# A change to a kernel

A Trainium2 kernel in raw Bass. Each change is traced through the code before it is run; then its result is given, and at the end why.

## The inputs

From the reference program:

~~~python
D_MODEL = 1024
BATCH = 1
SEQ = 512
DEPTH = 2
CHUNK = 64
GDN_HEADS = 8
GDN_DK = 128
GDN_DV = 128
GDN_CONV = 4
GDN_QK = GDN_HEADS * GDN_DK
GDN_V = GDN_HEADS * GDN_DV
GDN_IN = 2 * GDN_QK + 2 * GDN_V + 2 * GDN_HEADS
GDN_DT_MIN = 1e-3
GDN_DT_MAX = 1e-1
S5_GROUP = 16
S5_GROUPS = D_MODEL // S5_GROUP
S5_STATE = 64
S5_DT_MIN = 1e-3
S5_DT_MAX = 1e-1
D_FF = 11 * D_MODEL // 4
N_EXPERTS = 8
TOP_K = 2
D_FF_EXPERT = D_FF // 2
N_EVEN = (DEPTH + 1) // 2
N_ODD = DEPTH // 2
ALPHA = (2 * DEPTH) ** 0.25
BETA_INIT = (8 * DEPTH) ** -0.25
LN_EPS = 1e-5
NORM_EPS = 1e-6
HEAD_DIM = 64
A_HEADS = 6
A_NOPE = 64
A_ROPE = 32
A_V = 64
Q_LORA = 768
KV_LORA = 256
ROPE_THETA = 10000.0
B_HEADS = 6
DILATED_PATTERNS = ((128, 1), (512, 4), (2048, 16))
C_HEADS = 4
IDX_HEADS = 8
IDX_DIM = 64
TOPK_MAX = 256
Q_BLOCK = 128
A_WIDTH = A_HEADS * A_V
B_WIDTH = B_HEADS * HEAD_DIM
C_WIDTH = C_HEADS * HEAD_DIM
MIX_WIDTH = A_WIDTH + B_WIDTH + C_WIDTH
N_ALIBI = B_HEADS + C_HEADS
def setup_inputs(seed=0):
    out = dict(first_inputs(seed))
    for name, value in second_inputs(seed + 1).items():
        if name != "x":
            out[name + "_2"] = value
    return out
def setup_inputs(seed=0):
    import zlib
    import numpy as np
    out = dict(_drawn_inputs(seed))
    spreads = {}
    factors = {'gdn_norm_g': 6.693,
     's5_lam_re': 8.0,
     's5_lam_im': 3.652,
     's5_log_dt': 3.563,
     's5_b_re': 4.418,
     's5_b_im': 4.339,
     's5_c_re': 4.316,
     's5_c_im': 4.614,
     'moe_b_router': 8.0,
     'b_ada_2': 6.07,
     'q_norm_g_2': 8.0,
     'kv_norm_g_2': 8.0,
     'w_uk_2': 2.756}
    for name, (base, spread) in spreads.items():
        noise = np.random.default_rng([zlib.crc32(name.encode()), seed]).standard_normal(out[name].shape)
        drawn = base * np.exp(spread * noise) if base else spread * noise
        out[name] = jnp.asarray(drawn.astype(out[name].dtype))
    for name, factor in factors.items():
        out[name] = (out[name] * factor).astype(out[name].dtype)
    return out
~~~

## The kernel

This version passes the check below. Parts that the changes do not touch are left out, as marked.

~~~python
from contextlib import ExitStack
import numpy as np
import concourse.bass as bass
from concourse import mybir
F32 = mybir.dt.float32
F32R = mybir.dt.float32r
ALU = mybir.AluOpType
ACT = mybir.ActivationFunctionType
AX_X = mybir.AxisListType.X
P = 128
D = 1024
KD = D // P
S = 512
NT = S // P
BANK = 512
# ... lines 16 to 27 left out
EXPERTS = 8
ALL = slice(None)
RING = 4
RING_COLS = 2080
UP_COLS = 256
class Weights:
    def __init__(self, ring, ring_r, loaded, used):
        self.ring, self.ring_r, self.loaded, self.used = ring, ring_r, loaded, used
# ... lines 36 to 87 left out
    def sbuf(self, name, shape, ctx=None):
        return (ctx or self.ctx).enter_context(self.nc.sbuf_tensor(name, shape, F32))
class Stage:
    def __init__(self, prog, name):
        self.prog, self.name = prog, name
        self.loads, self.after = None, None
# ... lines 94 to 101 left out
    def counter(self, name):
        self.taken.append(self.free.pop(0))
        return self.taken[-1]
    def sync(self, f):
        self.loads = f
# ... lines 107 to 118 left out
        self.prog.dirty, self.prog.turn = self.taken, 1 - self.prog.turn
# ... lines 120 to 127 left out
def keep_busy(prog, bank, n):
    for _ in range(n):
        prog.nc.tensor.matmul(prog.ps[:, bank, 0:3 * P], prog.ident, prog.cst, start=True, stop=True)
# ... lines 131 to 147 left out
    def split_hi(self, act, j, only=slice(None)):
# ... lines 149 to 157 left out
    def split_lo(self, dve, j, only=slice(None)):
# ... lines 159 to 175 left out
def three_pass(nc, out, left, right, first, last, leave=None):
# ... lines 177 to 182 left out
def hi_slots(prog, own, name):
    return own.enter_context(prog.nc.sbuf_tensor(name, [P, 2, RING_COLS], F32R))[:, :, :]
# ... lines 185 to 188 left out
        for dst, src in pairs:
            sp.dma_start(dst, src).then_inc(landed, 16)
        sp.wait_ge(landed, 16 * len(pairs))
def project(prog, name, srcs, groups, hi=None, meanwhile=()):
    nc, W, ps = prog.nc, prog.weights, prog.ps
# ... lines 194 to 203 left out
        act_copied = st.counter("act_copied")
        dve_copied = st.counter("dve_copied")
# ... lines 206 to 255 left out
            def copy_out(i, g):
                if by_act[i]:
                    act.wait_ge(product, i + 1)
                    nc.scalar.activation(g[5], result(i), g[6] or ACT.Copy).then_inc(act_copied, 1)
# ... lines 260 to 262 left out
            def copy_out(i, g):
                if not by_act[i]:
                    dve.wait_ge(product, i + 1)
                    nc.vector.tensor_copy(g[5], result(i)).then_inc(dve_copied, 1)
            in_turn(lambda j: tiles.split_lo(dve, j), copy_out)
def first_stage(prog, inp, small):
    nc, ps, W = prog.nc, prog.ps, prog.weights
    x_rows = inp["x"][0].rearrange("(t p) n -> t p n", p=P)
    def bank(t, h):
        return ps[:, 2 * t + h, :].rearrange("p (k n) -> p k n", n=P)
    def features(x, t, h):
        return x[:, 4 * h:4 * h + 4, t * P:(t + 1) * P]
    with Stage(prog, "setup") as st:
        cst_landed, small_landed = st.counter("cst_landed"), st.counter("small_landed")
        x_landed = [st.counter(f"x_landed_{t}") for t in range(NT)]
        turned, hi_done = st.counter("turned"), st.counter("hi_done")
# ... lines 279 to 314 left out
def transpose_stage(prog, name, jobs, pool_side=None):
    nc, ps, ident = prog.nc, prog.ps, prog.ident
    with Stage(prog, name) as st:
        if pool_side:
            st.gpsimd(pool_side)
        turned = st.counter("turned")
        act_copied = st.counter("act_copied")
        dve_copied = st.counter("dve_copied")
# ... lines 323 to 335 left out
        def _(act):
            for i in range(0, len(jobs), 2):
                act.wait_ge(turned, i + 1)
                nc.scalar.activation(jobs[i][1], fit(jobs[i][1], out(i)), ACT.Copy).then_inc(act_copied, 1)
        @st.vector
        def _(dve):
            for i in range(1, len(jobs), 2):
                dve.wait_ge(turned, i + 1)
                nc.vector.tensor_copy(jobs[i][1], fit(jobs[i][1], out(i))).then_inc(dve_copied, 1)
def half_tiles(w):
    return [w[q * 4 * P:(q + 1) * 4 * P, h * BANK:(h + 1) * BANK].rearrange("(k p) n -> p k n", p=P)
            for h in range(2) for q in range(KD // 4)]
# ... lines 348 to 361 stand in the diff
        stats = prog.sbuf(name + "_stats", [P, NT, 12], own)
        mv = prog.sbuf(name + "_mv", [P, NT, 2], own)
        var, sd, rs = (prog.sbuf(name + n, [P, NT], own) for n in ("_var", "_sd", "_rs"))
        with Stage(prog, name) as st:
            turned, x_hi_done, x_lo_done = st.counter("turned"), st.counter("x_hi_done"), st.counter("x_lo_done")
            product, gated, added = st.counter("product"), st.counter("gated"), st.counter("added")
            landed, dve_link, var_ready = st.counter("landed"), st.counter("dve_link"), st.counter("var_ready")
            sd_ready, centred, normed = st.counter("sd_ready"), st.counter("centred"), st.counter("normed")
            stored, back, act_copied = st.counter("stored"), st.counter("turned_back"), st.counter("act_copied")
            dve_copied = st.counter("dve_copied")
# ... lines 372 to 378 stand in the diff
                if early:
# ... lines 380 to 389 stand in the diff
                    if k >= KD:
# ... lines 391 to 393 left out
                    for t in range(NT):
# ... lines 395 to 410 stand in the diff
                def multiply(h, t, k, w, leave):
                    j = 2 * h + k // 4
                    tiles.quarter(pe, j, k % 4)
                    m = three_pass(nc, ps[:, HALF * h + t, :], [x[:, k, t * P:(t + 1) * P] for x in (prog.x_hi, prog.x_lo)],
# ... lines 415 to 431 left out
                for t, k in second:
                    j = 2 + k // 4
# ... lines 434 to 445 stand in the diff
                    if feature is None:
                        act.wait_ge(turned, k + 1)
                    nc.scalar.activation(prog.x_hi[:, k, :], x_of(k), ACT.Copy).then_inc(x_hi_done, 1)
# ... lines 449 to 451 left out
                def scale(t):
                    act.wait_ge(inverted, t + 1)
# ... lines 454 to 460 stand in the diff
                for k in range(KD):
                    if k < tiles.QUARTERS:
                        tiles.split_hi(act, 0, slice(k, k + 1))
                    x_hi(k)
                    if k == tiles.QUARTERS - 1:
                        tiles.split_hi(act, 1)
                tiles.split_hi(act, 2)
# ... lines 468 to 474 stand in the diff
                if not last:
                    copy_back(NT - 2)
                    copy_back(NT - 1)
# ... lines 478 to 484 stand in the diff
            def _(dve):
# ... lines 486 to 490 left out
                def add(h, t):
                    c, n = slice(h * BANK, (h + 1) * BANK), h * NT + t
                    dve.wait_ge(product, n + 1)
                    if gate is None:
                        nc.vector.scalar_tensor_tensor(out=acc[:, t, c], in0=x_tok[:, t, c], scalar=ALPHA,
                                                       in1=ps[:, n, :], op0=ALU.mult, op1=ALU.add).then_inc(added, 1)
                    else:
# ... lines 498 to 500 left out
                        nc.vector.scalar_tensor_tensor(out=acc[:, t, c], in0=x_tok[:, t, c], scalar=ALPHA,
                                                       in1=acc[:, t, c], op0=ALU.mult, op1=ALU.add).then_inc(added, 1)
                def measure(h, t):
                    dve.wait_ge(added, h * NT + t + 1)
# ... lines 505 to 510 left out
                def centre(t):
                    nc.vector.scalar_tensor_tensor(out=acc[:, t, :], in0=acc[:, t, :], scalar=mv[:, t, 0:1], in1=gb[:, 0, :],
# ... lines 513 to 526 stand in the diff
                            dve.wait_ge(act_copied, 2 * t + h + 1)
                            nc.vector.tensor_tensor(features(prog.x_lo, t, h), bank(t, h), features(prog.x_hi, t, h).bitcast(F32),
                                                    ALU.subtract).then_inc(dve_copied, 1)
                        else:
                            dve.wait_ge(back, 2 * t + 2)
                            nc.vector.tensor_copy(features(prog.x_feat, t, h), bank(t, h)).then_inc(dve_copied, 1)
# ... lines 533 to 556 left out
                copy_back(0)
                spread(3)
# ... lines 559 to 582 stand in the diff
                    sp.wait_ge(loaded, 16 * len(meanwhile))
                if last:
                    for t in range(NT):
                        sp.wait_ge(done, t + 1)
                        sp.dma_start(prog.out[t * P:(t + 1) * P, :], x_tok[:, t, :]).then_inc(stored, 16)
                    sp.wait_ge(stored, 16 * NT)
            def bank(t, h):
                return ps[:, 2 * t + h, :].rearrange("p (k n) -> p k n", n=P)
# ... lines 591 to 597 stand in the diff
                                                ALU.subtract)
                    else:
                        dve.wait_ge(turned, 2 * t + 2)
                        nc.vector.tensor_copy(dst(prog.x_feat, t, h), bank(t, h))
            @st.vector
            def _(dve):
                link = linker(dve, dve_link)
                def measure(t):
                    for h in range(2):
                        m = nc.vector.bn_stats(stats[:, t, 6 * h:6 * h + 6], acc[:, t, h * BANK:(h + 1) * BANK])
                    link(m)
                    link(nc.vector.bn_aggr(mv[:, t, :], stats[:, t, :]))
# ... lines 610 to 625 stand in the diff
                    centre(t)
                    if t + 2 < NT:
                        measure(t + 2)
                    if not last and t >= 1:
                        copy_out(dve, t - 1)
                if not last:
# ... lines 632 to 659 stand in the diff
    SUM_BANK, ROW_BANK, BEHIND = 4, 5, 3
    with ExitStack() as own:
# ... lines 662 to 664 left out
        with Stage(prog, name) as st:
# ... lines 666 to 684 left out
            def _(pe):
# ... lines 686 to 700 left out
                for f in range(NF):
# ... lines 702 to 705 left out
                    for k in range(KD):
                        tiles.quarter(pe, f // 2, k // 2)
                        m = three_pass(nc, ps[:, f % 4, :], [x[:, k, (f % 2) * P:(f % 2 + 1) * P] for x in w],
                                       (prog.x_hi[:, k, :], prog.x_lo[:, k, :]), k == 0, k == KD - 1,
                                       (lambda m: W.leave(m, name, f // 2 - 1)) if k == 0 and f % 2 == 0 and f else None)
                    m.then_inc(product, 1)
                    if BEHIND <= f < NQK + BEHIND:
# ... lines 713 to 719 stand in the diff
                    act.wait_ge(convolved, f + 1)
# ... lines 721 to 773 left out
    nc, ps, W = prog.nc, prog.ps, prog.weights
# ... lines 775 to 814 left out
            def copy_out(j):
                c0, c1 = Z_TILES[j]
                for t in range(NT):
                    n = j * NT + t
                    act.wait_ge(product, n + 1)
                    m = nc.scalar.activation(z[:, t, c0:min(c1, D)], ps[:, n % BANKS, 0:min(c1, D) - c0], ACT.Silu)
                    if c1 > D:
                        m = nc.scalar.activation(ba[:, t, :], ps[:, n % BANKS, Z0:Z_COLS], ACT.Copy)
                    m.then_inc(copied, 1)
                    if c1 > D and t == NT - 1:
                        act.wait_ge(copied, n + 1)
                        act.sem_inc(ba_ready, 1)
# ... lines 827 to 875 left out
        self.prog, self.nc, self.ps, self.h0 = prog, prog.nc, prog.ps, h0
# ... lines 877 to 939 left out
        self.prog, self.nc, self.ps = prog, prog.nc, prog.ps
        self.jobs = [(x, t, hh) for t in range(NT) for hh in (0, HG) for x in range(2)]
        self.sources, self.outs, self.beta = (k, v), (k_tok, v_tok), beta
        self.turned, self.k_copied, self.v_copied = st.counter("turned"), st.counter("k_copied"), st.counter("v_copied")
    def bank(self, j):
        return self.ps[:, self.BANKS[j % 2], :]
# ... lines 946 to 1004 left out
    nc, ps = prog.nc, prog.ps
# ... lines 1006 to 1129 left out
    nc, ps = prog.nc, prog.ps
# ... lines 1131 to 1158 left out
        self.nc, self.ps, self.h0 = prog.nc, prog.ps, h0
# ... lines 1160 to 1178 left out
        nc, bank, cs = self.nc, self.ps[:, 1 + c % 2, :], slice(c * P, (c + 1) * P)
# ... lines 1180 to 1218 left out
        nc, ps, state = self.nc, self.ps, self.state
# ... lines 1220 to 1234 left out
    def copy_out(self, act, c):
        hs = slice(self.h0 * P, (self.h0 + HG) * P)
        act.wait_ge(self.o_ready, HG * (c + 1))
        self.nc.scalar.activation(self.out[:, c, hs], self.ps[:, 1 + c % 2, :], ACT.Copy).then_inc(self.o_copied, 1)
        act.wait_ge(self.o_copied, c + 1)
        if c >= 2:
            act.wait_ge(self.averaged, c - 1)
        self.nc.scalar.activation(self.sq[:, c % 2, :], self.out[:, c, hs], ACT.Square).then_inc(self.squared, 1)
def gdn_scan_decays(prog, name, scan_args, decay_args):
    LAST = NCH - 1
# ... lines 1245 to 1300 left out
def gdn_scan(prog, name, scan_args):
    LAST = NCH - 1
# ... lines 1303 to 1354 left out
        prog.level_masks = masks[:, :].rearrange("p (l n) -> p l n", n=HB)
# ... lines 1356 to 1394 left out
NJ = S // STEP
# ... lines 1396 to 1401 left out
def reduce_angle(nc, link, x, tmp, shift=0.0):
# ... lines 1403 to 1423 left out
        self.prog, self.nc, self.inp, self.s5 = prog, prog.nc, inp, s5
# ... lines 1425 to 1447 left out
        for dst, src in ((self.b, slice(0, 2)), (self.c, slice(2, 4))):
# ... lines 1449 to 1461 left out
    def loads(self, sp, split):
        if split == self.FIRST_SPLIT - 1:
            sp.wait_ge(self.poles_done, 1)
            self.load_block(sp, 0)
            self.load_block(sp, 1)
        for n in self.blocks_at(split):
            sp.wait_ge(self.weights_used, n + 1)
            self.load_block(sp, n + 2)
        e, j = divmod(split, N_TILES)
        n = self.q_at(e, (j - 4) // 2) if j >= 4 and j % 2 == 0 and j < N_UP + 4 else None
        if n is not None:
            sp.wait_ge(self.q_done, n + 1)
            sp.dma_start(self.prog.q_dram[:, :, n * self.QUADS:(n + 1) * self.QUADS], self.q
                         ).then_inc(self.q_stored, 16)
        if split == DEPTH * N_TILES - 1:
            sp.wait_ge(self.q_stored, 16 * self.n_q)
# ... lines 1478 to 1629 left out
                def copy_out(f):
                    act.wait_ge(proj.product, f + 1)
                    nc.scalar.activation(u_feat[:, f].rearrange("p i j -> p j i"),
                                         proj.out(f).rearrange("p (j i) -> p j i", i=STEP), ACT.Copy).then_inc(proj.act_copied, 1)
# ... lines 1634 to 1657 left out
    nc, ps, ident = prog.nc, prog.ps, prog.ident
    jobs = [(r, q0) for r in range(2) for q0 in range(0, PAIRS, 4)]
    with Stage(prog, name) as st:
        turned, act_copied, dve_copied = st.counter("turned"), st.counter("act_copied"), st.counter("dve_copied")
# ... lines 1662 to 1722 left out
    nc, ps, W = prog.nc, prog.ps, prog.weights
# ... lines 1724 to 1778 left out
    nc, ps = prog.nc, prog.ps
# ... lines 1780 to 1922 left out
    nc, ps = prog.nc, prog.ps
# ... lines 1924 to 1950 left out
    nc, ps = prog.nc, prog.ps
# ... lines 1952 to 1996 left out
PAD = 2 * EXPERTS
# ... lines 1998 to 2006 left out
TABLE_COLS = SLOTS + 2 * NT + EXPERTS
# ... lines 2008 to 2016 left out
        self.prog, self.parts, self.w = prog, parts, (w1, w3, w2)
# ... lines 2018 to 2068 left out
    def loads(self, sp):
        for j in range(RAW):
            sp.wait_ge(self.prog.expert_landed[j], 16)
            sp.sem_inc(self.landed[j], 16)
        def part(here, after, values, count):
            for j in range(count):
                sp.wait_ge(self.lo_done, values[j])
                sp.sem_inc(self.slot_free, 1)
                ahead = j + RAW
                self.load(sp, *((here, ahead) if ahead < N_TILES else (after, ahead - N_TILES)))
        with sp.Fori(0, self.parts - 1) as e:
            values = [sp.snap(e * N_TILES + (j + 1)) for j in range(N_TILES)]
            part(e, sp.snap(e + 1), values, N_TILES)
        part(self.parts - 1, None, [(self.parts - 1) * N_TILES + j + 1 for j in range(N_TILES)], N_TILES - RAW)
# ... lines 2083 to 2120 left out
class EndNorm:
    TILES = 3
    def __init__(self, prog, st, small, gamma, beta, gb_src):
        self.prog, self.nc, self.ps, self.acc = prog, prog.nc, prog.ps, prog.acc
        self.stats, self.mv, self.var, self.sd, self.rs = small
        self.gb, self.gb_src = (gamma, beta), gb_src
# ... lines 2127 to 2131 left out
    def loads(self, sp):
        sp.dma_start(self.gb[0], self.gb_src[:, 0]).then_inc(self.gamma_landed, 16)
        sp.dma_start(self.gb[1], self.gb_src[:, 1]).then_inc(self.beta_landed, 16)
    def bank(self, t, h):
        return self.ps[:, 2 * t + h, :].rearrange("p (k n) -> p k n", n=P)
    def features(self, x, t, h):
        return x[:, 4 * h:4 * h + 4, t * P:(t + 1) * P]
# ... lines 2139 to 2144 stand in the diff
                m.then_inc(self.turned, 1)
    def half_stats(self, dve, t, h, added, count):
        dve.wait_ge(added, count)
        self.nc.vector.bn_stats(self.stats[:, t, 6 * h:6 * h + 6], self.acc[:, t, h * BANK:(h + 1) * BANK]
# ... lines 2149 to 2154 left out
    def centre(self, dve, t):
        if t == 0:
            dve.wait_ge(self.gamma_landed, 16)
        self.nc.vector.scalar_tensor_tensor(out=self.acc[:, t, :], in0=self.acc[:, t, :], scalar=self.mv[:, t, 0:1], in1=self.gb[0],
                                            op0=ALU.subtract, op1=ALU.mult).then_inc(self.centred, 1)
        dve.wait_ge(self.sd_ready, t + 1)
        self.link(self.nc.vector.reciprocal(self.rs[:, t:t + 1], self.sd[:, t:t + 1]))
# ... lines 2162 to 2169 stand in the diff
            self.nc.vector.tensor_tensor(self.features(self.prog.x_lo, t, h), self.bank(t, h),
                                         self.features(self.prog.x_hi, t, h).bitcast(F32), ALU.subtract)
# ... lines 2172 to 2174 left out
    def high_parts(self, act, t):
        for h in range(2):
            act.wait_ge(self.turned, 2 * t + h + 1)
            self.nc.scalar.activation(self.features(self.prog.x_hi, t, h), self.bank(t, h), ACT.Copy).then_inc(self.x_hi_done, 1)
FREED = (((5, 7), 0), ((0, 1, 2, 3), FT + 3), ((4, 6), FT + 4))
def dense_parts(prog, st, buf, parts, w1, w3, w2, gates, beside=None, end=None):
    nc, ps = prog.nc, prog.ps
    x_hi, x_lo = prog.x_hi, prog.x_lo
    hid_hi, hid_lo, sig, prod, hi, lo = buf
    S_ = PartStream(prog, st, parts, w1, w3, w2, hi, lo)
    if beside:
        S_.in_pieces(st)
    acc_ready = st.counter("acc_ready")
# ... lines 2188 to 2191 left out
    down_ready, added = st.counter("down_ready"), st.counter("added")
    def bank(m, which):
        return 4 * ((m // 2) % 2) + 2 * which + m % 2
# ... lines 2195 to 2295 left out
    def vector(dve):
# ... lines 2297 to 2304 left out
        LAST = len(CHUNKS) - 1
# ... lines 2306 to 2374 left out
    def loads(sp):
        for j in range(RAW):
            sp.wait_ge(prog.first_landed[j], 16)
            sp.sem_inc(S_.landed[j], 16)
        beside.first_loads(sp, acc_ready)
        for n in range(parts * N_TILES):
            sp.wait_ge(S_.lo_done, n + 1)
            beside.loads(sp, n)
            if n + RAW < parts * N_TILES:
                S_.load(sp, *divmod(n + RAW, N_TILES))
            if n == parts * N_TILES - RAW:
                sp.wait_ge(hid_ready, parts * FT + 2)
# ... lines 2387 to 2393 stand in the diff
    homes = prog.x_free.rearrange("p k n -> p (k n)").rearrange("p (t n) -> p t n", n=D)
    both = prog.x_hi[:, :, 0:2 * SLOTS]
    xg = [both[:, :, part * SLOTS:(part + 1) * SLOTS] for part in range(2)]
    iota, token_id, first_row = table[:, 0:SLOTS], table[:, SLOTS:SLOTS + 2 * NT], table[:, SLOTS + 2 * NT:]
    LATE = SLOTS - P
    late, lower = slice(0, LATE), slice(LATE, P)
    S_ = PartStream(prog, st, EXPERTS, w1, w3, w2, hi, lo)
# ... lines 2401 to 2410 left out
    NC, LAST = len(CHUNKS), EXPERTS - 1
# ... lines 2412 to 2690 left out
    def gpsimd(pool):
# ... lines 2692 to 2733 left out
        ins.then_inc(acc_ready, 1)
        with pool.Fori(0, LAST) as e:
            expert(e, False)
        pool.wait_ge(home_ready, 2)
# ... lines 2738 to 2744 stand in the diff
    return (new("hid_hi", [P, FT, S]), new("hid_lo", [P, FT, S]),
            new("sig", [P, 2, S], F32), new("prod", [P, 2, S], F32),
            new("w_hi", [P, SPLITS, RING_COLS]), new("w_lo", [P, SPLITS, RING_COLS]))
def dense_ffn(prog, name, w1, w3, w2, parts, inp, s5, gb_src):
    with ExitStack() as own:
# ... lines 2750 to 2753 left out
        with Stage(prog, name) as st:
            loads, tensor, scalar, vector, gpsimd = dense_parts(prog, st, buf, parts, w1, w3, w2, None,
                                                                Parameters(prog, st, inp, s5),
                                                                EndNorm(prog, st, small, gamma, beta, gb_src))
            st.sync(loads)
            st.tensor(tensor)
# ... lines 2760 to 2766 stand in the diff
    with ExitStack() as own:
        def new(n, shape, dt=F32R):
            return own.enter_context(prog.nc.sbuf_tensor(f"{name}_{n}", shape, dt))
        pick, token, spot = gather
        rows_in = new("rows_in", [P, 2, D], F32)[:, :, :]
        buf = (rows_in, new("y", [P, 2, D], F32), new("moved", [P, D], F32),
               new("hid_hi", [P, FT, SLOT_PAD]), new("hid_lo", [P, FT, P]),
               new("sig", [P, 2, 2 * SLOTS], F32), new("prod", [P, 2, 2 * SLOTS], F32),
               new("total", [P, 2, 2 * SLOTS], F32), new("cross", [P, 2, 2 * SLOTS], F32),
               new("w_hi", [P, SPLITS, RING_COLS]), new("w_lo", [P, SPLITS, RING_COLS]),
               pick, token, spot,
               prog.second_home)
        with Stage(prog, name) as st:
            sparse = sparse_parts(prog, st, buf, *w, gates, place, chosen, table)
            dense = dense_parts(prog, st, dense_buf, EXPERTS, *w, gates)
            def either(i):
                def program(eng):
                    if i == 4:
                        late = slice(0, SLOTS - P)
                        for dst, at in ((rows_in[:, 0, :], spot[:, 0:1]), (rows_in[late, 1, :], spot[late, 1:2])):
                            eng.indirect_dma_start(out=dst, out_offset=None, in_=prog.x_rows,
                                                   in_offset=bass.IndirectOffsetOnAxis(ap=at, axis=0)
                                                   ).then_inc(prog.first_rows, 16)
                    fits = eng.value_load(flag[0:1, 0:1], min_val=0, max_val=1)
                    with eng.If(fits > 0):
                        sparse[i](eng)
                    with eng.Else():
                        eng.wait_ge(prog.first_rows, 32)
                        dense[i](eng)
                        if i == 4:
                            eng.dma_start(prog.y_rows[0, 0:1, :], prog.x_tok[0:1, 0, :]).then_inc(prog.row_stored, 16)
                            eng.wait_ge(prog.row_stored, 16)
                return program
# ... lines 2800 to 2806 stand in the diff
            st.vector(either(3))
            st.gpsimd(either(4))
def router(prog, inp, gates, place, left, flag, table, gather):
    nc, ps, W = prog.nc, prog.ps, prog.weights
    FILL, TAKEN = -3.0e38, -2.0e38
    with ExitStack() as own:
# ... lines 2813 to 2820 left out
        acc, x_tok = prog.acc, prog.x_tok
        gb = prog.sbuf("moe_gb", [P, 2, D], own)
        stats, mv = prog.sbuf("moe_stats", [P, NT, 12], own), prog.sbuf("moe_mv", [P, NT, 2], own)
        var, sd, rs = (prog.sbuf(f"moe_{n}", [P, NT], own) for n in ("var", "sd", "rs"))
# ... lines 2825 to 2828 left out
        LAST = NG - 1
# ... lines 2830 to 2833 left out
        def bank(t, h):
            return ps[:, 2 * (t % 2) + h, :].rearrange("p (k n) -> p k n", n=P)
# ... lines 2836 to 2841 left out
        with Stage(prog, "s5_glu") as st:
            product, gated = st.counter("product"), st.counter("gated")
            multiplied, summed = st.counter("multiplied"), st.counter("summed")
            landed, loaded, var_ready, sd_ready = (st.counter(n) for n in ("landed", "loaded", "var_ready", "sd_ready"))
            centred, normed, turned = st.counter("centred"), st.counter("normed"), st.counter("turned")
            x_hi_done, x_lo_done = st.counter("x_hi_done"), st.counter("x_lo_done")
            w_split, stored = st.counter("w_split"), st.counter("stored")
            scored, score_copied, score_turned = (st.counter(n) for n in ("scored", "score_copied", "score_turned"))
            link_sem, neg_ready, exped, chosen, ranked = (
# ... lines 2851 to 2974 left out
                def copy_out(t):
                    for h in range(2):
                        dve.wait_ge(x_hi_done, 2 * t + h + 1)
                        nc.vector.tensor_tensor(features(prog.x_lo, t, h), bank(t, h), features(prog.x_hi, t, h).bitcast(F32),
                                                ALU.subtract).then_inc(x_lo_done, 1)
# ... lines 2980 to 3053 left out
            def _(act):
                def gate(c, t, needed):
# ... lines 3056 to 3063 left out
                def copy_out(t):
                    for h in range(2):
                        act.wait_ge(turned, 2 * t + h + 1)
                        nc.scalar.activation(features(prog.x_hi, t, h), bank(t, h), ACT.Copy).then_inc(x_hi_done, 1)
# ... lines 3068 to 3077 left out
                done = 2 * LAST * NT
# ... lines 3079 to 3097 left out
def moe_layer(prog, inp):
    with ExitStack() as own:
        gates, place = (prog.sbuf(n, [P, NT, EXPERTS + 1], own) for n in ("moe_gates", "moe_place"))
        chosen = prog.sbuf("moe_chosen", [P, NT, PAD], own)
        flag = own.enter_context(prog.nc.sbuf_tensor("moe_fits", [P, 1], I32))
        table = prog.sbuf("moe_table", [P, TABLE_COLS], own)[:, :]
        def new(name, shape, dt):
# ... lines 3105 to 3115 stand in the diff
B_HEADS, C_HEADS, HD = 6, 4, 64
IDX_HEADS, IDX_DIM = 8, 64
# ... lines 3118 to 3157 left out
IN_GATE = IN_LATENT + Q_LORA + KV_LORA + 3 * C_HEADS * HD
# ... lines 3159 to 3163 left out
def plan_attention(W, inp, l):
# ... lines 3165 to 3171 left out
    gate = tiles(IN_GATE, IN_GATE + D, UP_COLS)
# ... lines 3173 to 3182 left out
    def __init__(self, prog, st, name, hi, srcs, groups, banks, pieces=1, at=0, size=None):
        self.at = at
        self.pieces = pieces
        self.nc, self.W, self.ps, self.name = prog.nc, prog.weights, prog.ps, name
# ... lines 3187 to 3189 left out
        self.act_copied, self.dve_copied = st.counter("act_copied"), st.counter("dve_copied")
# ... lines 3191 to 3194 left out
        self.last = {tile: i for i, g in enumerate(groups) for tile in self.tiles_of(g)}
# ... lines 3196 to 3223 left out
    def split_lo(self, dve, j, only=slice(None)):
# ... lines 3225 to 3295 left out
        for rows, cols, dst in self.groups[i][4]:
# ... lines 3297 to 3311 left out
        for rows, cols, dst in self.groups[i][4]:
# ... lines 3313 to 3319 left out
    def __init__(self, prog, st, heads, mem, o_banks, y, choice=None, reload=None):
        self.prog, self.nc, self.ps = prog, prog.nc, prog.ps
# ... lines 3322 to 3375 left out
        w, (scale, table, loaded, selected) = self.keys(u), self.heads[h][3:7]
# ... lines 3377 to 3382 left out
        scores, table = self.ps[:, u % 2, 0:w], table[:, S - w:S]
# ... lines 3384 to 3435 left out
        self.nc, self.top, self.done = prog.nc, top, 0
# ... lines 3437 to 3443 left out
        n, self.done = self.done, self.done + 1
# ... lines 3445 to 3455 left out
    nc, ps, mods = prog.nc, prog.ps, prog.mods
# ... lines 3457 to 3465 left out
        before = by_token[-1] + 1
# ... lines 3467 to 3568 left out
    nc, ps = prog.nc, prog.ps
# ... lines 3570 to 3581 left out
        done = [proj.finished(slots[2 * s]) + proj.finished(slots[2 * s + 1]) for s in range(att.steps)]
# ... lines 3583 to 3662 left out
    nc, ps, W = prog.nc, prog.ps, prog.weights
# ... lines 3664 to 3677 left out
        product, act_copied, dve_copied = st.counter("product"), st.counter("act_copied"), st.counter("dve_copied")
# ... lines 3679 to 3742 left out
            def copy_out(n):
                kind, x = jobs[n]
                if not by_act[n]:
                    return
                act.wait_ge(product, n + 1)
                if kind == "q":
                    nc.scalar.activation(qa[0:A_NOPE, 2 * x, :], out(n)[0:A_NOPE], ACT.Copy)
                    nc.scalar.activation(qa[0:A_NOPE, 2 * x + 1, :], out(n)[A_NOPE:P], ACT.Copy).then_inc(act_copied, 1)
                    return
                if kind == "v" and x == 0:
                    act.wait_ge(rotated, len(xs))
                nc.scalar.activation(xs[1 + x] if kind == "r" else va[:, x, :], out(n), ACT.Copy).then_inc(act_copied, 1)
# ... lines 3755 to 3785 left out
            def copy_out(n):
                kind, x = jobs[n]
                if by_act[n]:
                    return
                dve.wait_ge(product, n + 1)
                if kind == "k":
                    nc.vector.tensor_copy(ka[0:A_NOPE, 2 * x, :], out(n)[0:A_NOPE])
                    nc.vector.tensor_copy(ka[0:A_NOPE, 2 * x + 1, :], out(n)[A_NOPE:P]).then_inc(dve_copied, 1)
                    return
                if x >= 2:
                    dve.wait_ge(rotated, x - 1)
                if x == 0:
                    dve.wait_ge(landed, 16)
                here = turn_rows[x]
                nc.vector.tensor_tensor(tmp[here, x % 2, :], out(n), sin[here], ALU.mult).then_inc(dve_copied, 1)
# ... lines 3801 to 3828 left out
    nc, ps, mods = prog.nc, prog.ps, prog.mods
# ... lines 3830 to 3838 left out
        done = [proj.finished(slots[2 * s]) + proj.finished(slots[2 * s + 1]) for s in range(att.steps)]
# ... lines 3840 to 3902 left out
        gate = new("gate", [P, KD, S], own)
# ... lines 3904 to 3970 left out
                    return (tile, side * P, P, None, (gate[:, k, :], half[:, :], gate[:, k, :], None), "gate")
                return (tile, side * P, P, None, (gate[:, k, :], y[:, k, :], y[:, k, :], y[:, k, :]), "gate")
# ... lines 3973 to 3992 left out
    prog.q_dram = prog.nc.dram_tensor("s5_q", (P, 2, PAIRS, STEP + 1, GC), F32).ap()
    prog.mods = prog.sbuf("mods", [P, DEPTH, 3 * KD])[:, :, :]
    prog.ada_par = prog.sbuf("ada_par", [P, DEPTH, 3 * KD])[:, :, :]
# ... lines 3996 to 3999 left out
    prog.slot_table = inp["slot_table"]
    prog.x_rows = prog.nc.dram_tensor("x_rows", (S, D), F32).ap()
    prog.home_landed = [prog.ctx.enter_context(prog.nc.semaphore(f"home_landed_{t}")) for t in range(NT)]
    prog.row_stored = prog.ctx.enter_context(prog.nc.semaphore("row_stored"))
    prog.second_home = prog.ctx.enter_context(prog.nc.sbuf_tensor("second_home", [P, 2, NT], U32))[:, :, :]
    prog.home_ends = prog.sbuf("home_ends", [P, 4, NT])[:, :, :]
    prog.y_rows = prog.nc.dram_tensor("y_rows", (EXPERTS, SLOTS, D), F32).ap()
    prog.table_loaded = [prog.ctx.enter_context(prog.nc.semaphore(f"table_loaded_{i}")) for i in range(TABLES)]
    prog.table_loads = [0] * TABLES
    for l in range(DEPTH):
        plan_attention(W, inp, l)
    prog.u_last_stored = prog.ctx.enter_context(prog.nc.semaphore("u_last_stored"))
    prog.u_landed = prog.ctx.enter_context(prog.nc.semaphore("u_landed"))
# ... lines 4013 to 4054 left out
def build(nc, inp, out):
    with ExitStack() as ctx:
# ... lines 4057 to 4059 left out
        def twins(name, shape):
            with ExitStack() as first:
                plain = prog.sbuf(name, shape, first)
            return plain, ctx.enter_context(nc.sbuf_tensor(name + "_r", shape, F32R))
# ... lines 4064 to 4127 left out
~~~

## The check

Each version is built for the chip and then run in the instruction-level simulator with its race detector on. The run must end, and the outputs must be finite and agree with the reference within bounds. A version can fail by a data race, a semaphore race, a deadlock, NaN or inf, wrong values, a read of memory that it has not written, or a refusal by the build. The simulator fills memory that was never written with NaN and refuses most reads of bytes that still belong to an earlier tile. The race detector takes semaphore waits and drains, with what follows from them, as order. Queue order serves between TensorE's matmuls and transposes, except in the row-tile case below; on another engine it does not order a compute instruction's write after an earlier compute instruction's read, whatever the distance. It also counts as data races, when nothing orders them, two engines on one PSUM bank and 32-partition quadrant, reads included; two matmuls from different row tiles of one tiling mode into one bank and quadrant; and two Pool instructions in which different Q7 cores both read or both write the same 16 partitions, the cores being counted from each operand's start partition. A wait on an engine's compute instruction covers its earlier compute instructions. Most reads of SBUF or PSUM bytes last written under another tensor's name are refused, padding included.

## Change 1, to the kernel above

~~~diff
--- before.py
+++ after.py
@@ -348,14 +348,17 @@
 def out_norm(prog, name, gb_src, gate=None, feature=None, last=False, split=True, early=None):
     nc, ps, W, acc, x_tok = prog.nc, prog.ps, prog.weights, prog.acc, prog.x_tok
     AHEAD, HALF = 3, 4
+    ON_POOL = 3 if gate is None else 2
     second = [(t, k) for ts, ks in (((0, 1), (0, 4)), ((0, 1), (4, KD)), ((2,), (0, KD)), ((3,), (0, KD)))
               for t in ts for k in range(*ks)]
     def x_of(k):
         return ps[:, HALF + k % HALF, :] if feature is None else feature[:, k, :]
     def bank(t, h):
-        return ps[:, 2 * (t % 2) + h, :].rearrange("p (k n) -> p k n", n=P)
+        return ps[:, 2 * t + h, :].rearrange("p (k n) -> p k n", n=P)
     def features(x, t, h):
         return x[:, 4 * h:4 * h + 4, t * P:(t + 1) * P]
+    def columns(h):
+        return slice(h * BANK, (h + 1) * BANK)
     with ExitStack() as own:
         hi = hi_slots(prog, own, name + "_hi")
         gb = prog.sbuf(name + "_gb", [P, 2, D], own)
@@ -372,7 +375,7 @@
             inverted, scaled, on_pool = st.counter("inverted"), st.counter("scaled"), st.counter("shifted")
             tiles = SplitTiles(prog, st, name, hi)
             def norm_of(t):
-                return (on_pool, t + 1) if t < NT - 1 else (normed, 1)
+                return (on_pool, t + 1) if t < ON_POOL else (normed, t - ON_POOL + 1)
             @st.sync
             def _(sp):
                 sp.dma_start(gb[:, :, :], gb_src).then_inc(landed, 16)
@@ -380,10 +383,13 @@
                     early(sp)
                 if last:
                     W.fill(sp, name)
-                    for t in range(NT):
+                    for t in range(NT - 1):
                         sp.wait_ge(*norm_of(t))
                         sp.dma_start(prog.out[t * P:(t + 1) * P, :], x_tok[:, t, :]).then_inc(stored, 16)
-                    sp.wait_ge(stored, 16 * NT)
+                    for h in range(2):
+                        sp.wait_ge(normed, NT - ON_POOL + h)
+                        sp.dma_start(prog.out[(NT - 1) * P:, columns(h)], x_tok[:, NT - 1, columns(h)]).then_inc(stored, 16)
+                    sp.wait_ge(stored, 16 * (NT + 1))
             @st.tensor
             def _(pe):
                 def turn(k):
@@ -395,16 +401,15 @@
                         m = nc.tensor.transpose(ps[:, HALF + k % HALF, t * P:(t + 1) * P], acc[:, t, k * P:(k + 1) * P], prog.ident)
                     m.then_inc(turned, 1)
                 def turn_back(t):
-                    pe.wait_ge(added, NT)
+                    pe.wait_ge(added, NT + 2 * (t // 2))
                     if t == NT - 1:
-                        pe.wait_ge(added, NT + 1)
-                        keep_busy(prog, NT, 5)
+                        keep_busy(prog, NT, 3 if gate is None else 6)
+                        pe.wait_ge(added, 2 * NT)
                     pe.wait_ge(*norm_of(t))
-                    if t >= 2:
-                        pe.wait_ge(act_copied, (2 if split else 1) * (t - 1))
-                        pe.wait_ge(dve_copied, (2 if split else 1) * (t - 1))
                     for k in range(KD):
-                        m = nc.tensor.transpose(ps[:, 2 * (t % 2) + k // 4, (k % 4) * P:(k % 4 + 1) * P],
+                        if t == NT - 1 and k == KD // 2:
+                            pe.wait_ge(normed, NT - ON_POOL + 1)
+                        m = nc.tensor.transpose(ps[:, 2 * t + k // 4, (k % 4) * P:(k % 4 + 1) * P],
                                                 x_tok[:, t, k * P:(k + 1) * P], prog.ident)
                         if k % 4 == 3:
                             m.then_inc(back, 1)
@@ -434,12 +439,12 @@
                     if j not in held:
                         held[j] = tiles.take(pe, j)
                     multiply(1, t, k, held[j], {(0, 0): 1, (3, 4): 2}.get((t, k)))
-                    if (t, k) == (2, KD - 1) and not last:
+                    if (t, k) == (NT - 1, KD - 3) and not last:
                         turn_back(0)
                 if not last:
                     for t in range(1, NT):
                         turn_back(t)
-                    keep_busy(prog, NT, 2)
+                    keep_busy(prog, NT, 2 if gate is None else 1)
             @st.scalar
             def _(act):
                 def x_hi(k):
@@ -454,7 +459,7 @@
                     act.wait_ge(centred, t + 1)
                     nc.scalar.activation(acc[:, t, :], acc[:, t, :], ACT.Copy, scale=rs[:, t:t + 1]).then_inc(scaled, 1)
                 def copy_back(t):
-                    for h in range(2) if split else (0,):
+                    for h in range(2) if split or t < NT - 1 else (0,):
                         act.wait_ge(back, 2 * t + h + 1)
                         nc.scalar.activation(features(prog.x_hi if split else prog.x_feat, t, h), bank(t, h), ACT.Copy
                                              ).then_inc(act_copied, 1)
@@ -468,7 +473,7 @@
                 tiles.split_hi(act, 3)
                 for t in range(NT):
                     root(t)
-                    if t < NT - 1:
+                    if t < ON_POOL:
                         scale(t)
                     if t >= 2 and not last:
                         copy_back(t - 2)
@@ -478,7 +483,7 @@
             @st.gpsimd
             def _(pool):
                 pool.wait_ge(landed, 16)
-                for t in range(NT - 1):
+                for t in range(ON_POOL):
                     pool.wait_ge(scaled, t + 1)
                     nc.gpsimd.tensor_tensor(x_tok[:, t, :], acc[:, t, :], gb[:, 1, :], ALU.add).then_inc(on_pool, 1)
             @st.vector
@@ -513,14 +518,15 @@
                                                    op0=ALU.subtract, op1=ALU.mult).then_inc(centred, 1)
                     dve.wait_ge(sd_ready, t + 1)
                     nc.vector.reciprocal(rs[:, t:t + 1], sd[:, t:t + 1]).then_inc(inverted, 1)
-                    if t < NT - 1:
+                    if t < ON_POOL:
                         return
                     dve.wait_ge(inverted, t + 1)
                     dve.wait_ge(centred, t + 1)
-                    nc.vector.scalar_tensor_tensor(out=x_tok[:, t, :], in0=acc[:, t, :], scalar=rs[:, t:t + 1], in1=gb[:, 1, :],
-                                                   op0=ALU.mult, op1=ALU.add).then_inc(normed, 1)
+                    for c in (columns(0), columns(1)) if t == NT - 1 else (slice(0, D),):
+                        nc.vector.scalar_tensor_tensor(out=x_tok[:, t, c], in0=acc[:, t, c], scalar=rs[:, t:t + 1], in1=gb[:, 1, c],
+                                                       op0=ALU.mult, op1=ALU.add).then_inc(normed, 1)
                 def copy_back(t):
-                    if last:
+                    if last or not split and t < NT - 1:
                         return
                     for h in range(2) if split else (1,):
                         if split:
@@ -559,24 +565,22 @@
                 centre(3)
                 for t in range(1, NT):
                     copy_back(t)
-def layer_norm(prog, name, gain, shift_src, last=False, split=True, meanwhile=()):
+def layer_norm(prog, name, gain, shift, last=False, split=True, meanwhile=()):
     nc, ps, acc, x_tok = prog.nc, prog.ps, prog.acc, prog.x_tok
     with ExitStack() as own:
-        shift = prog.sbuf(name + "_shift", [P, D], own)
         stats = prog.sbuf(name + "_stats", [P, NT, 12], own)
         mv = prog.sbuf(name + "_mv", [P, NT, 2], own)
         var = prog.sbuf(name + "_var", [P, NT], own)
         sd = prog.sbuf(name + "_sd", [P, NT], own)
         rs = prog.sbuf(name + "_rs", [P, NT], own)
         with Stage(prog, name) as st:
-            loaded, shifts_landed = st.counter("loaded"), st.counter("shifts_landed")
+            loaded = st.counter("loaded")
             dve_link, var_ready = st.counter("dve_link"), st.counter("var_ready")
             sd_ready, centred = st.counter("sd_ready"), st.counter("centred")
             done, stored = st.counter("done"), st.counter("stored")
             turned, act_copied = st.counter("turned"), st.counter("act_copied")
             @st.sync
             def _(sp):
-                sp.dma_start(shift[:, :], shift_src).then_inc(shifts_landed, 16)
                 for dst, src in meanwhile:
                     sp.dma_start(dst, src).then_inc(loaded, 16)
                 if meanwhile:
@@ -591,7 +595,7 @@
             def dst(x, t, h):
                 return x[:, 4 * h:4 * h + 4, t * P:(t + 1) * P]
             def copy_out(dve, t):
-                for h in range(2) if split else (1,):
+                for h in range(2) if split else (1,) if t == NT - 1 else ():
                     if split:
                         dve.wait_ge(act_copied, 2 * t + h + 1)
                         nc.vector.tensor_tensor(dst(prog.x_lo, t, h), bank(t, h), dst(prog.x_hi, t, h).bitcast(F32),
@@ -610,16 +614,15 @@
                     nc.vector.tensor_scalar(var[:, t:t + 1], mv[:, t, 1:2], LN_EPS, None, ALU.add).then_inc(var_ready, 1)
                 def centre(t):
                     if t == 0:
-                        dve.wait_ge(prog.norm_landed, 16)
+                        dve.wait_ge(prog.norm_landed, 32)
                     nc.vector.scalar_tensor_tensor(out=acc[:, t, :], in0=acc[:, t, :], scalar=mv[:, t, 0:1], in1=gain,
                                                    op0=ALU.subtract, op1=ALU.mult).then_inc(centred, 1)
                     dve.wait_ge(sd_ready, t + 1)
                     link(nc.vector.reciprocal(rs[:, t:t + 1], sd[:, t:t + 1]))
                     dve.wait_ge(centred, t + 1)
-                    if t == 0:
-                        dve.wait_ge(shifts_landed, 16)
-                    nc.vector.scalar_tensor_tensor(out=x_tok[:, t, :], in0=acc[:, t, :], scalar=rs[:, t:t + 1], in1=shift[:, :],
-                                                   op0=ALU.mult, op1=ALU.add).then_inc(done, 1)
+                    for c in (slice(0, BANK), slice(BANK, D)) if t == NT - 1 else (slice(0, D),):
+                        nc.vector.scalar_tensor_tensor(out=x_tok[:, t, c], in0=acc[:, t, c], scalar=rs[:, t:t + 1],
+                                                       in1=shift[:, c], op0=ALU.mult, op1=ALU.add).then_inc(done, 1)
                 measure(0)
                 measure(1)
                 for t in range(NT):
@@ -632,28 +635,34 @@
                     copy_out(dve, NT - 1)
             @st.scalar
             def _(act):
+                def copy_out(t):
+                    for h in range(2) if split or t < NT - 1 else (0,):
+                        act.wait_ge(turned, 2 * t + h + 1)
+                        nc.scalar.activation(dst(prog.x_hi if split else prog.x_feat, t, h), bank(t, h), ACT.Copy
+                                             ).then_inc(act_copied, 1)
                 for t in range(NT):
                     act.wait_ge(var_ready, t + 1)
                     nc.scalar.activation(sd[:, t:t + 1], var[:, t:t + 1], ACT.Sqrt).then_inc(sd_ready, 1)
+                    if not last and t >= 2:
+                        copy_out(t - 2)
                 if not last:
-                    for t in range(NT):
-                        for h in range(2) if split else (0,):
-                            act.wait_ge(turned, 2 * t + h + 1)
-                            nc.scalar.activation(dst(prog.x_hi if split else prog.x_feat, t, h), bank(t, h), ACT.Copy
-                                                 ).then_inc(act_copied, 1)
+                    copy_out(NT - 2)
+                    copy_out(NT - 1)
             @st.tensor
             def _(pe):
                 if not last:
-                    keep_busy(prog, 7, 12)
+                    keep_busy(prog, 7, 9)
                     for t in range(NT):
                         pe.wait_ge(done, t + 1)
                         for k in range(KD):
+                            if t == NT - 1 and k == KD // 2:
+                                pe.wait_ge(done, NT + 1)
                             m = nc.tensor.transpose(ps[:, 2 * t + k // 4, (k % 4) * P:(k % 4 + 1) * P],
                                                     x_tok[:, t, k * P:(k + 1) * P], prog.ident)
                             if k % 4 == 3:
                                 m.then_inc(turned, 1)
                         if t < NT - 1:
-                            keep_busy(prog, 7, 3)
+                            keep_busy(prog, 7, 2)
 def gdn_conv(prog, name, dests, taps, hi, conv, sq, sums, room, rows):
     nc, W, ps = prog.nc, prog.weights, prog.ps
     NF, PAD, NQK = len(dests), 3, 2 * HEADS
@@ -713,7 +722,7 @@
                         sum_squares(f - BEHIND)
                     if f == NQK + BEHIND + 1:
                         turn_rows()
-                keep_busy(prog, 7, 7)
+                keep_busy(prog, 7, 6)
             @st.scalar
             def _(act):
                 def silu(f):
@@ -2139,6 +2148,8 @@
     def turn(self, pe, t):
         pe.wait_ge(self.normed, t + 1)
         for k in range(KD):
+            if t == NT - 1 and k == KD // 2:
+                pe.wait_ge(self.normed, NT + 1)
             m = self.nc.tensor.transpose(self.ps[:, 2 * t + k // 4, (k % 4) * P:(k % 4 + 1) * P],
                                          self.prog.x_tok[:, t, k * P:(k + 1) * P], self.prog.ident)
             if k % 4 == 3:
@@ -2162,8 +2173,9 @@
         dve.wait_ge(self.centred, t + 1)
         if t == 0:
             dve.wait_ge(self.beta_landed, 16)
-        self.nc.vector.scalar_tensor_tensor(out=self.prog.x_tok[:, t, :], in0=self.acc[:, t, :], scalar=self.rs[:, t:t + 1],
-                                            in1=self.gb[1], op0=ALU.mult, op1=ALU.add).then_inc(self.normed, 1)
+        for c in (slice(0, BANK), slice(BANK, D)) if t == NT - 1 else (slice(0, D),):
+            self.nc.vector.scalar_tensor_tensor(out=self.prog.x_tok[:, t, c], in0=self.acc[:, t, c], scalar=self.rs[:, t:t + 1],
+                                                in1=self.gb[1][:, c], op0=ALU.mult, op1=ALU.add).then_inc(self.normed, 1)
     def low_parts(self, dve, t):
         for h in range(2):
             dve.wait_ge(self.x_hi_done, 2 * t + h + 1)
@@ -2387,7 +2399,10 @@
                 end.loads(sp)
         prog.weights.fill(sp, "ffn")
         prog.weights.fill(sp, "ffn")
-    return loads if beside else S_.loads, tensor, scalar, vector, gpsimd
+    def loads_alone(sp):
+        S_.loads(sp)
+        sp.wait_ge(acc_ready, 1)
+    return loads if beside else loads_alone, tensor, scalar, vector, gpsimd
 def sparse_parts(prog, st, buf, w1, w3, w2, gates, place, chosen, table):
     nc, ps = prog.nc, prog.ps
     rows_in, y, moved, hid_hi, hid_lo, sig, prod, total, cross, hi, lo, pick, token, spot, home = buf
@@ -2738,7 +2753,10 @@
         for t in range(NT):
             fetch(homes[:, t, :], y_all[0:LAST * SLOTS], home[:, 0, t:t + 1], first_landed)
         expert(LAST, True)
-    return S_.loads, tensor, scalar, vector, gpsimd
+    def loads(sp):
+        S_.loads(sp)
+        sp.wait_ge(acc_ready, 1)
+    return loads, tensor, scalar, vector, gpsimd
 def dense_buffers(prog, own, name):
     def new(n, shape, dt=F32R):
         return own.enter_context(prog.nc.sbuf_tensor(f"{name}_{n}", shape, dt))
@@ -2760,7 +2778,7 @@
             st.scalar(scalar)
             st.vector(vector)
             st.gpsimd(gpsimd)
-def moe_experts(prog, name, w, gates, place, chosen, flag, table, gather, gain, gain_src):
+def moe_experts(prog, name, w, gates, place, chosen, flag, table, gather, gain, shift, gb_src):
     nc = prog.nc
     with ExitStack() as own:
         dense_buf = dense_buffers(prog, own, name + "_dense")
@@ -2800,7 +2818,8 @@
             def loads(sp):
                 sp.wait_ge(prog.slots_landed, 16)
                 either(0)(sp)
-                sp.dma_start(gain, gain_src).then_inc(prog.norm_landed, 16)
+                sp.dma_start(gain, gb_src[:, 0]).then_inc(prog.norm_landed, 16)
+                sp.dma_start(shift, gb_src[:, 1]).then_inc(prog.norm_landed, 16)
             st.sync(loads)
             st.tensor(either(1))
             st.scalar(either(2))
@@ -3105,11 +3124,12 @@
             return own.enter_context(prog.nc.sbuf_tensor("moe_" + name, shape, dt))
         pick, token, spot = new("pick", [P, NT, SLOTS], F32R), new("token", [P, NT, 2], F32R), new("spot", [P, 2], U32)
         gain = new("gain", [P, D], F32)[:, :]
+        shift = prog.x_tok[:, NT - 1, :]
         gather = pick[:, :, :], token[:, :, :], spot[:, :]
         router(prog, inp, gates[:, :, 0:EXPERTS], place, chosen, flag, table, gather)
         moe_experts(prog, "moe", (inp["moe_w1"][0], inp["moe_w3"][0], inp["moe_w2"][0]), gates, place,
-                    chosen[:, :, 0:EXPERTS], flag, table, gather, gain, inp["ln_gb"][3][:, 0])
-        layer_norm(prog, "moe_ln", gain, inp["ln_gb"][3][:, 1], split=False)
+                    chosen[:, :, 0:EXPERTS], flag, table, gather, gain, shift, inp["ln_gb"][3])
+        layer_norm(prog, "moe_ln", gain, shift, split=False)
 NEG = -1.0e30
 A_HEADS, A_NOPE, A_ROPE, A_V = 6, 64, 32, 64
 Q_LORA, KV_LORA = 768, 256
~~~

### Trace

1. Diff in order.
- `out_norm` head: `ON_POOL` 3 or 2; `bank(t, h)` goes from `2 * (t % 2) + h` to `2 * t + h`, so all eight PSUM banks; new `columns(h)`.
- `norm_of` and sync: counts `on_pool` and `normed`; the last output tile is stored in two halves, `stored` 16 * 5.
- `turn_back`: waits on `added` change, `keep_busy` moves ahead of a wait, the `act_copied` and `dve_copied` waits go, a mid-tile wait on `normed` comes in, target bank `2 * t + k // 4`.
- `turn_back(0)` is called later; the trailing `keep_busy` count changes.
- ACT `copy_back`, pool loop, DVE `centre` and DVE `copy_back`: a new division of work.
- `layer_norm`: `shift` is an SBUF operand, `norm_landed` 32, halves for tile 3, ACT copies interleaved, `keep_busy` counts on bank 7.
- `gdn_conv`: `keep_busy` count 6.
- `EndNorm`: tile 3 normed in halves.
- `dense_parts` and `sparse_parts`: sync waits `acc_ready` >= 1 at the end of the loads.
- `moe_experts` and `moe_layer`: `shift = prog.x_tok[:, NT - 1, :]` is loaded by DMA.

2. `norm_of`. With `ON_POOL = 3`, t = 0, 1, 2 give `on_pool` 1, 2, 3 and t = 3 gives `normed` 1, with the second half at 2 = `NT - ON_POOL + 1`. With `ON_POOL = 2`, t = 2 gives `normed` 1, t = 3 gives 2 and its second half gives 3. Sync waits `NT - ON_POOL + h`: 1 and 2, or 2 and 3. Stores: 3 + 2 = 5, and 16 * 5 is awaited. The counts agree.

3. ACT scales only t < `ON_POOL`, and the pool runs the same range. DVE returns early for those t and otherwise waits `inverted` and `centred` before the fused write. The two halves of tile 3 name disjoint columns. Operands are SBUF on DVE, which is legal.

4. Does `turn_back` overwrite product banks that are still unread? Products sit in `ps[:, HALF * h + t, :]`, read by `add(h, t)`, which increments `added` to n + 1 with n = bank. `turn_back(0)` and `turn_back(1)` wait `added` 4 and write banks 0 to 3. `turn_back(2)` waits 4 + 2 = 6 and writes banks 4 and 5, whose adds are numbers 5 and 6. `turn_back(3)` waits 8 before writing banks 6 and 7. Where a gate exists, `added` still comes from the later accumulate, after the gate's read. The transposes themselves are covered.

5. `keep_busy(prog, NT, ...)`. Its body is `matmul(prog.ps[:, bank, 0:3 * P], prog.ident, prog.cst, start=True, stop=True)`, so with NT = 512 / 128 = 4 it writes bank 4, columns 0 to 383, on all 128 partitions. Formerly transposes went to banks 0 to 3, and bank 4 held only a product already added. Who holds bank 4 now? `2 * t + k // 4` with t = 2 and k = 0..3 is bank 4: the transposed first half of tile 2.

6. PE order after the products: `turn_back(0)`, `turn_back(1)`, `turn_back(2)`, `turn_back(3)`. `turn_back(2)` raises `back` to 5 after bank 4 and 6 after bank 5. `turn_back(3)` then runs `pe.wait_ge(added, 6)`, already satisfied, followed at once by `keep_busy(prog, NT, 3 if gate is None else 6)` into bank 4. The reader is ACT's `copy_back(2)`: `act.wait_ge(back, 5)`, then `activation(features(..., 2, 0), bank(2, 0), ACT.Copy)` from bank 4.

7. Can something on PE order that keep_busy write after ACT's read? The former `pe.wait_ge(act_copied, ...)` and `pe.wait_ge(dve_copied, ...)` are removed. What remains before the matmuls is `added` and, from `turn_back(2)`, `norm_of(2)`. ACT's program is root(0), root(1), root(2), copy_back(0), root(3), copy_back(1), and only afterwards `copy_back(NT - 2)`. Neither `added` nor `norm_of(2)` follows from `copy_back(2)`. Nothing closes it.

8. The other direction is open as well: ACT's read is released by `back` 5, which precedes the keep_busy matmuls. The PE matmul and the ACT read of the same bytes are therefore unordered. The Trainium skill, on PSUM, says two engines on one bank and quadrant at once collide and must be guarded by semaphore. The trailing `keep_busy(prog, NT, 2 if gate is None else 1)` also writes bank 4. Before it PE has waited `normed` for tile 3, which depends on root(3) at most, again ahead of `copy_back(2)`. This holds in every `out_norm` with `last=False`, split or not, since the ACT loop covers h = 0 in both. For split, DVE also reads `bank(2, 0)` for the low part, after ACT's copy and thus later still.

9. Beyond the race, if the matmul lands first the copied features are the constants of `cst`, finite but wrong.

10. `layer_norm`. Its `keep_busy` uses bank 7, which holds the second half of tile 3, and runs only before t = 3's transposes (`if t < NT - 1`). That is closed. `done` reaches 5, and the mid-tile wait is `NT + 1` = 5. For non-split, ACT takes both halves of tiles 0 to 2 and h = 0 of tile 3, and DVE takes h = 1 of tile 3 after `turned` 8.

11. `shift` aliases x_tok tile 3. The DVE writes it in place, per half, with in1 equal to out. Earlier DVE reads of shift by tiles 0 to 2 precede the `centred` wait of t = 3, which covers earlier DVE instructions. Both loads share `norm_landed` and the wait is the full 32. The DMA into x_tok follows `acc_ready` >= 1; the sparse increment `ins.then_inc(acc_ready, 1)` is printed, while the reads before it, and the dense increment, are in left-out lines.

12. `EndNorm`: `normed` reaches 5, and `turn` waits 4, then 5 at k = 4. `self.gb[1][:, c]` matches x_tok's columns. No fault there.

13. Weighing: the bookkeeping of counts is consistent, and the aliasing of x_tok closes on what is printed. The bank renumbering leaves `keep_busy` pointing at bank 4 while tile 2's first half waits there for ACT. That is unordered on every schedule of a non-last `out_norm`, so the forecast is a data race on PSUM, with wrong values only as its consequence.

Verdict before the run: it fails with a data race (chance of passing: 4 in 100).

### Result

The version failed with a data race.

~~~text
PsumBankConflict: PSUM bank conflict (core 0): Activation READ(ps) and the earlier PE WRITE(ps) both use PSUM bank 4, partitions 0-31, and nothing orders them: the earlier instruction is PE instruction #2797 and engine Activation is only synchronized with PE instructions through #2790.
Prior Instruction I-5195 :  PE Matmult out=[dt.float32@ps_set+2048:[[4096, 128], [1, 384]]] in=[dt.float32@cst_set:[[384, 128], [1, 384]], dt.float32@cst_set:[[384, 128], [1, 128]]] start_tensor_calc=True stop_tensor_calc=True tile_size=(128, 128) tile_position=(0, 0) 
Current Instruction I-5269 : ACT Activation wait:S[even_13]>=5 out=[dt.float32r@x_feat_r_set+256:[[4096, 128], [512, 4], [1, 128]]] in=[dt.float32@ps_set+2048:[[4096, 128], [1, 512]], 0, 1, 0] func=ActivationFunctionType.Copy  update:S[even_14]++1
~~~

## Trying a fix

Steps 5 to 8 found it: bank 4 in the message is `keep_busy(prog, NT, ...)`, and `S[even_13]>=5` is ACT's wait on `back` before reading `bank(2, 0)`. Both calls need a bank whose readers have finished; tile 0's bank 0 is the earliest available.

~~~diff
--- before.py
+++ after.py
@@ -404,5 +404,8 @@
                     pe.wait_ge(added, NT + 2 * (t // 2))
                     if t == NT - 1:
-                        keep_busy(prog, NT, 3 if gate is None else 6)
+                        pe.wait_ge(act_copied, 2)
+                        if split:
+                            pe.wait_ge(dve_copied, 2)
+                        keep_busy(prog, 0, 3 if gate is None else 6)
                         pe.wait_ge(added, 2 * NT)
                     pe.wait_ge(*norm_of(t))
@@ -445,5 +448,5 @@
                     for t in range(1, NT):
                         turn_back(t)
-                    keep_busy(prog, NT, 2 if gate is None else 1)
+                    keep_busy(prog, 0, 2 if gate is None else 1)
             @st.scalar
             def _(act):
~~~

ACT's first two `act_copied` increments end its reads of banks 0 and 1; with `split`, DVE's first two end its own. Without `split`, DVE never reads tile 0. Both `keep_busy` calls then follow every reader of bank 0. The copies of tile 0 need only `turn_back(0)` and earlier statistics, so the new waits should not deadlock. The main risk is a hidden second fault, likeliest around `acc_ready` and the aliased `shift`, whose other users are partly left out. Chance of passing: 80 in 100.

The patched version passed the check.

The run confirms the cure of the bank conflict; the patched version was not run on a chip. The filler stays ahead of the `added` >= `2 * NT` wait but now waits for tile 0's copies. "tile 0's bank 0 is the earliest available" is false for the first call: bank 6 is already free there, because `norm_of(2)` follows from `measure(1, 2)`, which waits `added` >= 7. The moved trailing call was not tested alone.

## Why change 1 failed

The rule is the Trainium skill's PSUM page and the message: two engines on one bank and quadrant need a semaphore between them. Before the change, transposes filled banks 0 to 3, and `added` >= `NT + 1` had released bank 4 for the filler. The fault could show on a chip: a collision error, or part of tile 2 overwritten before ACT reads it. That was not run.

The trace in hindsight. The forecast of a data race was right. Steps 5 to 8 decided it. The removed waits that step 7 names reached only to `copy_back(1)` and, in `turn_back(3)`, stood after `keep_busy`, so they would not have closed it.

Step 6 is wrong on one point: `turn_back(0)` is called at `(NT - 1, KD - 3)`, before the last two `multiply` calls, not after the products. The race does not depend on it.

Step 9 is too wide: "the copied features are the constants of `cst`" can hold for 384 of the 512 columns read; the last 128 keep the transposed tile.

Step 13 says the aliasing "closes on what is printed", but step 11 itself rests on left-out lines for the dense `acc_ready` increment and the reads before it. The patched version keeps that aliasing and passes in the simulator.

To carry over. When a change moves PSUM tiles to other banks, check each filler matmul that names a fixed bank against every owner of that bank: the filler has to come after the last read of one owner and before the first write of the next.
